# Reordering of DMA queues, expert-weight prefetch and first-block evacuation between the token mixer and the expert loop

A Trainium2 kernel in Tile, reviewed for correctness before it was run.

## The reference

~~~python
import math
import jax, jax.numpy as jnp
from jax import lax
import numpy as np
D_MODEL = 1024
BATCH = 1
SEQ = 1024
DEPTH = 1
PLE_DIM = 256
WIDTH_A = 1024
CONV_A = 3
WIDTH_B = 1024
CONV_B = 31
N_GROUPS = 4
EXPERTS_PER_GROUP = 8
N_EXPERTS = N_GROUPS * EXPERTS_PER_GROUP
TOP_K_IN_GROUP = 2
D_EXPERT = 512
ROW_BLOCK = 128
EPS = 1e-6
IN_COLS = 3 * WIDTH_A + 2 * WIDTH_B + 2 * D_MODEL
kernel_name = "hybrid_conv_conformer_hiermoe_ple"
def rmsnorm(x, g):
    xf = x.astype(jnp.float32)
    y = xf * lax.rsqrt(jnp.mean(xf * xf, axis=-1, keepdims=True) + EPS)
    return (y * g.astype(jnp.float32)).astype(x.dtype)
def layernorm(x, g, b):
    xf = x.astype(jnp.float32)
    mu = jnp.mean(xf, axis=-1, keepdims=True)
    var = jnp.mean(jnp.square(xf - mu), axis=-1, keepdims=True)
    y = (xf - mu) * lax.rsqrt(var + EPS)
    return (y * g.astype(jnp.float32) + b.astype(jnp.float32)).astype(x.dtype)
def causal_dwconv(u, w):
    k, c = w.shape
    return lax.conv_general_dilated(
        u, w.astype(u.dtype)[:, None, :], window_strides=(1,), padding=[(k - 1, 0)],
        dimension_numbers=("NWC", "WIO", "NWC"), feature_group_count=c)
def token_mixer(h, w_in, conv_a_w, w_out_a, conv_b_w, conv_b_b, ln_b_g, ln_b_b, w_out_b, b_gate, w_o):
    proj = h @ w_in
    cuts = [WIDTH_A, 2 * WIDTH_A, 3 * WIDTH_A, 3 * WIDTH_A + WIDTH_B, 3 * WIDTH_A + 2 * WIDTH_B]
    a_b, a_c, a_x, c_val, c_gate, gates = jnp.split(proj, cuts, axis=-1)
    y_a = (a_b * causal_dwconv(a_c * a_x, conv_a_w)) @ w_out_a
    u = c_val * jax.nn.sigmoid(c_gate)
    u = causal_dwconv(u, conv_b_w) + conv_b_b
    u = jax.nn.silu(layernorm(u, ln_b_g, ln_b_b))
    y_b = u @ w_out_b
    g = jax.nn.sigmoid(gates + b_gate)
    g_a, g_b = jnp.split(g, 2, axis=-1)
    return (g_a * y_a + g_b * y_b) @ w_o
def hierarchical_moe(h, w_rg, b_rg, w_re, b_re, w_gate, w_up, w_down):
    bsz, seq, d = h.shape
    t = bsz * seq
    hf = h.reshape(t, d)
    g_logits = (hf @ w_rg + b_rg).astype(jnp.float32)
    g_prob = jax.nn.softmax(g_logits, axis=-1)
    grp = jnp.argmax(g_logits, axis=-1).astype(jnp.int32)
    p_grp = jnp.take_along_axis(g_prob, grp[:, None], axis=-1)
    e_logits = (hf @ w_re + b_re).astype(jnp.float32).reshape(t, N_GROUPS, EXPERTS_PER_GROUP)
    e_logits = jnp.take_along_axis(e_logits, grp[:, None, None], axis=1)[:, 0]
    top_v, top_i = lax.top_k(e_logits, TOP_K_IN_GROUP)
    gate_w = jax.nn.softmax(top_v, axis=-1) * p_grp
    expert_id = grp[:, None] * EXPERTS_PER_GROUP + top_i.astype(jnp.int32)
    n_assign = t * TOP_K_IN_GROUP
    flat_e = expert_id.reshape(n_assign)
    flat_w = gate_w.reshape(n_assign)
    order = jnp.argsort(flat_e)
    sorted_e = flat_e[order]
    tok = order // TOP_K_IN_GROUP
    counts = jnp.bincount(flat_e, length=N_EXPERTS)
    padded = (counts + ROW_BLOCK - 1) // ROW_BLOCK * ROW_BLOCK
    start = jnp.cumsum(counts) - counts
    pad_end = jnp.cumsum(padded)
    pad_start = pad_end - padded
    dest = pad_start[sorted_e] + (jnp.arange(n_assign, dtype=jnp.int32) - start[sorted_e])
    n_blocks = -(-(n_assign + N_EXPERTS * (ROW_BLOCK - 1)) // ROW_BLOCK)
    buf = jnp.zeros((n_blocks * ROW_BLOCK, d), hf.dtype).at[dest].set(hf[tok])
    block_start = jnp.arange(n_blocks, dtype=jnp.int32) * ROW_BLOCK
    block_expert = jnp.minimum(jnp.searchsorted(pad_end, block_start, side="right"), N_EXPERTS - 1)
    def expert_block(args):
        xb, e = args
        a = xb @ w_gate[e]
        b = xb @ w_up[e]
        return (jax.nn.silu(a) * b) @ w_down[e]
    y_buf = lax.map(expert_block, (buf.reshape(n_blocks, ROW_BLOCK, d), block_expert)).reshape(-1, d)
    y = y_buf[dest] * flat_w[order][:, None].astype(hf.dtype)
    out = jax.ops.segment_sum(y, tok, num_segments=t)
    return out.reshape(bsz, seq, d)
def setup_inputs(seed: int = 0) -> dict:
    key = jax.random.key(seed)
    ks = jax.random.split(key, 32)
    n = lambda k, shape, s: jax.random.normal(k, shape, jnp.float32) * s
    L, D = DEPTH, D_MODEL
    return {
        "x": n(ks[0], (BATCH, SEQ, D), 1.0),
        "p": n(ks[1], (DEPTH, BATCH, SEQ, PLE_DIM), 1.0),
        "mix_norm_g": 1.0 + n(ks[2], (L, D), 0.02),
        "w_in": n(ks[3], (L, D, IN_COLS), D ** -0.5),
        "conv_a_w": n(ks[4], (L, CONV_A, WIDTH_A), CONV_A ** -0.5),
        "w_out_a": n(ks[5], (L, WIDTH_A, D), WIDTH_A ** -0.5),
        "conv_b_w": n(ks[6], (L, CONV_B, WIDTH_B), CONV_B ** -0.5),
        "conv_b_b": n(ks[7], (L, WIDTH_B), 0.02),
        "ln_b_g": 1.0 + n(ks[8], (L, WIDTH_B), 0.02),
        "ln_b_b": n(ks[9], (L, WIDTH_B), 0.02),
        "w_out_b": n(ks[10], (L, WIDTH_B, D), WIDTH_B ** -0.5),
        "b_gate": n(ks[11], (L, 2 * D), 0.02),
        "w_o": n(ks[12], (L, D, D), D ** -0.5),
        "ffn_norm_g": 1.0 + n(ks[13], (L, D), 0.02),
        "w_router_group": n(ks[14], (L, D, N_GROUPS), D ** -0.5),
        "b_router_group": n(ks[15], (L, N_GROUPS), 0.01),
        "w_router_expert": n(ks[16], (L, D, N_EXPERTS), D ** -0.5),
        "b_router_expert": n(ks[17], (L, N_EXPERTS), 0.01),
        "w_exp_gate": n(ks[18], (L, N_EXPERTS, D, D_EXPERT), D ** -0.5),
        "w_exp_up": n(ks[19], (L, N_EXPERTS, D, D_EXPERT), D ** -0.5),
        "w_exp_down": n(ks[20], (L, N_EXPERTS, D_EXPERT, D), D_EXPERT ** -0.5),
        "ple_norm_g": 1.0 + n(ks[21], (L, D), 0.02),
        "w_ple_gate": n(ks[22], (L, D, D), D ** -0.5),
        "w_ple_proj": n(ks[23], (L, PLE_DIM, D), PLE_DIM ** -0.5),
        "final_norm_g": 1.0 + n(ks[24], (D,), 0.02),
    }
def reference(x, p, mix_norm_g, w_in, conv_a_w, w_out_a, conv_b_w, conv_b_b, ln_b_g, ln_b_b,
              w_out_b, b_gate, w_o, ffn_norm_g, w_router_group, b_router_group, w_router_expert,
              b_router_expert, w_exp_gate, w_exp_up, w_exp_down, ple_norm_g, w_ple_gate, w_ple_proj,
              final_norm_g):
    for i in range(DEPTH):
        h = rmsnorm(x, mix_norm_g[i])
        x = x + token_mixer(h, w_in[i], conv_a_w[i], w_out_a[i], conv_b_w[i], conv_b_b[i],
                            ln_b_g[i], ln_b_b[i], w_out_b[i], b_gate[i], w_o[i])
        h = rmsnorm(x, ffn_norm_g[i])
        x = x + hierarchical_moe(h, w_router_group[i], b_router_group[i], w_router_expert[i],
                                 b_router_expert[i], w_exp_gate[i], w_exp_up[i], w_exp_down[i])
        hp = rmsnorm(x, ple_norm_g[i])
        x = x + jax.nn.sigmoid(hp @ w_ple_gate[i]) * (p[i] @ w_ple_proj[i])
    return rmsnorm(x, final_norm_g)
_drawn_inputs = setup_inputs
def setup_inputs(seed=0):
    import zlib
    import numpy as np
    out = dict(_drawn_inputs(seed))
    spreads = {}
    factors = {'conv_b_b': 3.19,
     'ln_b_g': 4.443,
     'ln_b_b': 10.896,
     'b_gate': 4.237,
     'b_router_group': 64.0,
     'b_router_expert': 20.176,
     'ple_norm_g': 64.0,
     'final_norm_g': 8.122,
     'ffn_norm_g': 3.361}
    for name, (base, spread) in spreads.items():
        noise = np.random.default_rng([zlib.crc32(name.encode()), seed]).standard_normal(out[name].shape)
        drawn = base * np.exp(spread * noise) if base else spread * noise
        out[name] = __import__('jax').numpy.asarray(drawn.astype(out[name].dtype))
    for name, factor in factors.items():
        out[name] = (out[name] * factor).astype(out[name].dtype)
    return out
~~~

## The kernel before

This version passed the check below.

Parts that the change does not touch are left out, as marked.

~~~python
from contextlib import ExitStack
import concourse.bass as bass
import concourse.tile as tile
from concourse import mybir
from concourse.bass_primitives_rust import RegisterHandles
from concourse._compat import with_exitstack
from concourse.expressions_rust import RuntimeValue
from concourse.masks import make_identity
F32 = mybir.dt.float32
F32R = mybir.dt.float32r
BF16 = mybir.dt.bfloat16
I32 = mybir.dt.int32
U32 = mybir.dt.uint32
AF = mybir.ActivationFunctionType
OP = mybir.AluOpType
AX = mybir.AxisListType
PSUM = bass.MemoryType.PSUM
DRAM = bass.MemoryType.DRAM
T = 1024
D = 1024
NT = 8
KT = 8
KB = 31
NE = 32
DE = 512
CAP = 1024
EPS = 1e-6
ROOT = D ** -0.5
OOB = 1 << 20
NOV = 30
HOLE = (0, 1)
LAST = (8, 20, 32)
PROJ = 16
CUT = 7
PLATE = 2
AHEAD = 5
PASSES = ((0, 0), (0, 1), (1, 0))
PARTS = 4
RETIRE = 42
SIZES = (18, 19, 21, 22)
A0, A1, A2, B1, B2, B3 = range(6)
KINDS = {
    "L": (((32, A0),),),
    "N": (((64, A0),),),
# ... lines 45 to 50 left out
FIXED = 3
SLOTS = "NLLLNSNSNBLXNLMLALLNBNLLNMLLNLSL"
UNITS = [(s, blocks) for s, k in enumerate(SLOTS) for blocks in KINDS[k]]
ROWS = [sum(r for blocks in KINDS[k] for r, _ in blocks) for k in SLOTS]
BY_SIZE = sorted(range(FIXED, 32), key=lambda s: -ROWS[s])
@with_exitstack
def layer_kernel(ctx: ExitStack, tc: tile.TileContext, A, out, dbg=None):
    nc = tc.nc
    w_in = A["w_in"][0]
    dram = ctx.enter_context(tc.tile_pool(name="dram", bufs=1, space=DRAM))
    const = ctx.enter_context(tc.tile_pool(name="const", bufs=1))
    pairs = ctx.enter_context(ExitStack())
    psum = pairs.enter_context(tc.tile_pool(name="psum", bufs=1, space=PSUM))
    u_dram = dram.tile([8, 128, T], F32, name="u_dram")
    mixa_dram = dram.tile([8, 128, T], F32, name="mixa_dram")
    gb_dram = dram.tile([8, 128, T], F32, name="gb_dram")
    x2_dram = dram.tile([T, D], F32, name="x2_dram")
    h2_dram = dram.tile([T, D], F32, name="h2_dram")
    y_dram = dram.tile([2 * T, D], F32, name="y_dram")
    table = dram.tile([NE * CAP, 2], I32, name="table")
    def tpsum():
        return psum.tile([128, 512], F32, name="tp", bufs=2)
    def mpsum():
        return psum.tile([128, 2, 512], F32, name="mm", bufs=3)
    def flat(t):
        return t.rearrange("p a b -> p (a b)")
    def row_bcast(src, pool, name, eng):
        t = pool.tile([128, D], F32, name=name, bufs=1)
        eng.dma_start(t, bass.AP(tensor=src.tensor, offset=src.offset, ap=[[0, 128], [1, D]]))
        return t
    def split(h, l, src):
# ... lines 82 to 91 left out
    ident = const.tile([128, 128], F32, name="ident")
    make_identity(nc, ident)
    mhalf = const.tile([128, 8], F32, name="mhalf")
    nc.gpsimd.memset(mhalf, -0.5)
    ones_col = const.tile([128, 1], F32, name="ones_col")
    nc.vector.memset(ones_col, 1.0)
    NV = 7
    V_MG, V_CB, V_LG, V_LB, V_GA, V_GB, V_PG = range(NV)
    gcol = const.tile([128, 8], F32, name="gcol")
    def vec(i, k):
        return vecs[:, i * 8 + k:i * 8 + k + 1]
    wtok = const.tile([128, NT, 2], F32, name="wtok")
    slots = const.tile([1, 2, NE], I32, name="slots")
    idx0 = const.tile([128, 2], I32, name="idx0")
    idxf = const.tile([128, 6, FIXED, 2], I32, name="idxf")
    idx = const.tile([128, 6, NE, 2], I32, name="idx")
    place = const.tile([NE, NE], F32, name="place")
    cap_row = const.tile([1, NE], F32, name="cap_row")
    srow = const.tile([1, 2, NE], F32, name="srow")
    iota_s = const.tile([1, NE], F32, name="iota_s")
    ovi = const.tile([1, 2 * NOV + 1], I32, name="ovi")
    const.tile([128, 104], F32, name="pad")
    big = ctx.enter_context(tc.tile_pool(name="big", bufs=1))
    mix = ctx.enter_context(ExitStack())
    front = mix.enter_context(ExitStack())
    wrawp = front.enter_context(tc.tile_pool(name="wrawp", bufs=3))
    wring = front.enter_context(tc.tile_pool(name="wring", bufs=2))
    vecs = wring.tile([128, NV * 8], F32, name="vecs", bufs=1)
    cw = wring.tile([128, 8, 34], F32, name="cw", bufs=1)
    wring.tile([128, 184], F32, name="padw", bufs=1)
    bufA = [big.tile([128, 2048], F32R, name=f"a{i}") for i in range(8)]
    bufB = [big.tile([128, 2048], F32R, name=f"b{i}") for i in range(8)]
    hT = [[a[:, i * T:(i + 1) * T] for a in bufA] for i in range(2)]
    Y = [[b[:, i * T:(i + 1) * T] for b in bufB] for i in range(2)]
    def wchunk(src, c0, load_only=False):
        raw = wrawp.tile([128, KT, 128], F32, name="wraw")
        nc.sync.dma_start(raw, src[:, c0:c0 + 128].rearrange("(k p) n -> p k n", p=128))
        wh = wring.tile([128, KT, 128], F32R, name="wh")
        wl = wring.tile([128, KT, 128], F32R, name="wl")
# ... lines 131 to 145 left out
    with tc.tile_pool(name="s0", bufs=1, side="right") as s0:
        vrow = s0.tile([NV * 8, 128], F32, name="vrow")
        crow = s0.tile([34, D], F32, name="crow")
        small = [("mix_norm_g", V_MG, 1), ("conv_b_b", V_CB, 1), ("ln_b_g", V_LG, 1), ("ln_b_b", V_LB, 1),
                 ("b_gate", V_GA, 2), ("ple_norm_g", V_PG, 1)]
        xs, first = [], []
        for tb in range(NT):
            if tb == 4:
                first = [wchunk(w_in, (4 - i) * D, load_only=True) for i in range(2)]
            xt = s0.tile([128, D], F32, name=f"xt{tb}")
            nc.sync.dma_start(xt, A["x"][0, tb * 128:(tb + 1) * 128, :])
            xs.append(xt)
            if tb == 0:
                for n, i, m in small:
                    nc.scalar.dma_start(vrow[i * 8:(i + m) * 8, :], A[n][0].rearrange("(k p) -> k p", p=128))
                nc.scalar.activation(s0.tile([128, 1], F32, name="warm"), mhalf[:, 0:1], AF.Square)
        sq = s0.tile([128, D], F32, name="sq")
        def norm_rows(hf):
            for tb in range(hf * 4, hf * 4 + 4):
                ss = s0.tile([128, 1], F32, name="ss", bufs=4)
# ... lines 166 to 169 left out
                rs = s0.tile([128, 1], F32, name="rs", bufs=4)
                rstd_of(rs, ss)
                nc.vector.tensor_scalar(xs[tb], xs[tb], rs, None, op0=OP.mult)
        def hT_rows(hf, ks):
            cols = slice(hf * 512, (hf + 1) * 512)
            for k in ks:
                tp = tpsum()
                for j in range(4):
                    nc.tensor.transpose(tp[:, j * 128:(j + 1) * 128], xs[hf * 4 + j][:, k * 128:(k + 1) * 128], ident)
                nc.scalar.activation(hT[0][k][:, cols], tp, AF.Copy, scale=vec(V_MG, k))
                nc.vector.scalar_tensor_tensor(hT[1][k][:, cols], tp, vec(V_MG, k), hT[0][k][:, cols].bitcast(F32),
                                               op0=OP.mult, op1=OP.subtract)
        fps = []
        with tc.manual_schedule(engines={mybir.EngineType.Pool, mybir.EngineType.DVE, mybir.EngineType.Activation}):
# ... lines 184 to 188 left out
            nc.vector.tensor_copy(vecs, tp[:, :NV * 8])
            split(*first[0])
            fps += [mpsum() for _ in range(2)]
            hT_rows(0, range(2))
            split(*first[1])
            hT_rows(0, range(2, KT))
            nc.vector.tensor_copy(gcol, vecs[:, V_PG * 8:V_PG * 8 + 8])
            for i in range(2):
                proj_half(first[i], fps[i], hT, 0)
            norm_rows(1)
            hT_rows(1, range(KT))
# ... lines 200 to 203 left out
    for i in range(2):
        proj_half(first[i], fps[i], hT, 1)
    with tc.tile_pool(name="s1", bufs=2) as s1:
        for cb in range(8):
            pg = proj(w_in, 4 * D + cb * 128, hT) if cb else flat(fps[0])
            sg = s1.tile([128, T], F32, name="tmp", bufs=2)
            nc.scalar.activation(sg, pg, AF.Sigmoid)
            pv = proj(w_in, 3 * D + cb * 128, hT) if cb else flat(fps[1])
            u = s1.tile([128, KB - 1 + T], F32, name="u")
            nc.gpsimd.memset(u[:, :KB - 1], 0.0)
            nc.vector.tensor_tensor(u[:, KB - 1:], pv, sg, op=OP.mult)
            acc = s1.tile([128, T], F32, name="acc")
            nc.scalar.activation(acc, u[:, :T], AF.Identity, scale=cw[:, cb, 0:1], bias=vec(V_CB, cb))
            pc = proj(w_in, D + cb * 128, hT)
            cx = s1.tile([128, T], F32, name="tmp", bufs=2)
            nc.scalar.activation(cx, pc, AF.Copy)
            px = proj(w_in, 2 * D + cb * 128, hT)
            m = s1.tile([128, 32 + T], F32, name="m", bufs=1)[:, :2 + T]
            nc.gpsimd.memset(m[:, :2], 0.0)
            nc.vector.tensor_tensor(m[:, 2:], px, cx, op=OP.mult)
            c3 = s1.tile([128, T], F32, name="c3", bufs=1)
# ... lines 225 to 235 left out
    rt = mix.enter_context(tc.tile_pool(name="rt", bufs=1, side="right"))
    wr = rt.tile([128, KT, 40], F32, name="wr")
# ... lines 238 to 240 left out
    fcol = rt.tile([128, KT], F32, name="fcol")
    nc.gpsimd.dma_start(fcol, A["ffn_norm_g"][0].rearrange("(k p) -> p k", p=128))
    nc.gpsimd.tensor_tensor(wr, wr, fcol[:, :, None].to_broadcast([128, KT, 40]), op=OP.mult)
    fill = rt.tile([128, 64], I32, name="fill")
# ... lines 245 to 247 left out
    pay = rt.tile([128, NT, 2, 2], I32, name="pay")
# ... lines 249 to 251 left out
    iota_e = rt.tile([128, NE], F32, name="iota_e")
    nc.gpsimd.iota(iota_e, pattern=[[1, NE]], base=0, channel_multiplier=0, allow_small_or_imprecise_dtypes=True)
    nc.gpsimd.tensor_copy(iota_s, iota_e[0:1])
    iota_r = rt.tile([128, 64], F32, name="iota_r")
    nc.gpsimd.iota(iota_r, pattern=[[1, 64]], base=0, channel_multiplier=0, allow_small_or_imprecise_dtypes=True)
    payf = rt.tile([128, NT, 2], F32, name="payf")
    nc.gpsimd.iota(payf, pattern=[[128, NT], [0, 2]], base=-OOB, channel_multiplier=1,
                   allow_small_or_imprecise_dtypes=True)
    firsts = rt.tile([64, 2], F32, name="firsts")
    tri = rt.tile([128, 128], BF16, name="tri")
# ... lines 262 to 264 left out
    ones_f = rt.tile([NE, NE], F32, name="ones_f")
    nc.gpsimd.memset(ones_f, 1.0)
    ones_b = rt.tile([128, 128], BF16, name="ones_b")
    nc.gpsimd.memset(ones_b, 1.0)
    br = rt.tile([128, 40], F32, name="br")
# ... lines 270 to 274 left out
    bias = rt.tile([NE, NE], F32, name="bias")
# ... lines 276 to 278 left out
    rank_row = rt.tile([NE, NE], F32, name="rank_row")
# ... lines 280 to 283 left out
    e_col = rt.tile([NE, 1], F32, name="e_col")
    nc.gpsimd.iota(e_col, pattern=[[0, 1]], base=0, channel_multiplier=1, allow_small_or_imprecise_dtypes=True)
    nc.gpsimd.memset(idx[64:, 5], OOB)
    acum = rt.tile([128, NE], BF16, name="acum")
    nc.gpsimd.memset(acum, 0.0)
    with tc.tile_pool(name="s2", bufs=2) as s2:
        def gate(c0, vi, ob):
            p = proj(w_in, c0 + ob * 128, hT)
            g = s2.tile([128, T], F32, name="g")
            nc.scalar.activation(g, p, AF.Sigmoid, bias=vec(vi, ob))
            return g
        def token_stat(acc, name):
# ... lines 296 to 298 left out
            st = s2.tile([128, 32], F32, name=name, bufs=1)[:, :8]
            nc.vector.tensor_scalar(st, tp[:, :8], 1.0 / D, None, op0=OP.mult)
            return st
        def token_bcast(st, name):
            b = s2.tile([128, T], F32, name=name, bufs=1)
# ... lines 304 to 310 left out
        def u_tile(cb):
            ut = s2.tile([128, T], F32, name="ut", bufs=2)
            nc.scalar.dma_start(ut, u_dram[cb])
            return ut
        def branch_a(ob):
            g = gate(5 * D, V_GA, ob)
            pa = proj(A["w_out_a"][0], ob * 128, Y)
            ma = s2.tile([128, T], F32, name="ma")
            nc.vector.tensor_tensor(ma, pa, g, op=OP.mult)
            nc.gpsimd.dma_start(mixa_dram[ob], ma)
        stat = s2.tile([128, T], F32, name="stat", bufs=1)
# ... lines 322 to 332 left out
        for cb in range(8):
# ... lines 334 to 337 left out
            else:
                nc.scalar.activation(ut, ut, AF.Square)
                nc.vector.tensor_tensor(stat, stat, ut, op=OP.add)
        rs = token_stat(stat, "var")
        rstd_of(rs, rs)
        rsb = token_bcast(rs, "rsb")
        for ob in range(8):
            g = gate(6 * D, V_GB, ob)
            nc.gpsimd.dma_start(gb_dram[ob], g)
        S = Y
# ... lines 348 to 353 left out
        M = [a.rearrange("p (i k t) -> p i k t", i=2, k=KT) for a in bufA]
        for ob in range(8):
            pb = proj(A["w_out_b"][0], ob * 128, S)
            ma = s2.tile([128, T], F32, name="ma")
            nc.scalar.dma_start(ma, mixa_dram[ob])
            g = s2.tile([128, T], F32, name="g")
# ... lines 360 to 364 left out
    E = mybir.EngineType
    hand = ctx.enter_context(ExitStack())
    hand.enter_context(tc.manual_schedule(engines={E.PE, E.Activation, E.DVE, E.SP}))
    WO = Y
    for k in range(KT):
        raw = wrawp.tile([128, D], F32, name="wraw")
        nc.sync.dma_start(raw, A["w_o"][0, k * 128:(k + 1) * 128, :])
        split(WO[0][k], WO[1][k], raw)
    front.close()
    mpw = ctx.enter_context(tc.tile_pool(name="mpw", bufs=1))
    s4 = mix.enter_context(tc.tile_pool(name="s4", bufs=2))
    s4x = mix.enter_context(tc.tile_pool(name="s4x", bufs=3))
    gf = row_bcast(A["ffn_norm_g"][0], s4, "gf", nc.sync)
    scat = []
    def mm_units(act, w, nk, done, halves=False):
        ps, units = [], []
        def unit(k, i, a, b, hf):
            if not ps or halves and (k, i) == (0, 0):
                ps.append(mpsum())
            nc.tensor.matmul(ps[-1][:, hf], act(a, k), w(b, k)[:, hf * 512:(hf + 1) * 512],
                             start=(k == 0 and i == 0), stop=(k == nk - 1 and i == 2))
            if (k, i) == (nk - 1, 2) and (halves or hf == 1):
                done(ps[-1], hf) if halves else done(ps[-1])
        order = [(k, i, hf) for k in range(nk) for i in range(3) for hf in range(2)]
        if halves:
            order.sort(key=lambda t: t[2])
        return [lambda k=k, i=i, hf=hf: unit(k, i, *PASSES[i], hf) for k, i, hf in order]
    xin = {}
    on_rows, last = {}, []
    due = []
    clock = [0]
    def tick(units):
        for u in units:
            while due and due[0][0] <= clock[0]:
                due.pop(0)[1]()
            u()
            clock[0] += 1
    def later(n, f):
        due.append((clock[0] + n, f))
        due.sort(key=lambda t: t[0])
    def stats():
        return [s4.tile([128, n], F32, name=i, bufs=2) for i, n in (("ss", 2), ("rs", 1))]
    def square(x2, cols, ss):
        nc.scalar.activation(s4.tile([128, D], BF16, name="sq", bufs=1)[:, cols], x2[:, cols], AF.Square, scale=ROOT,
                             accum_out=ss)
    def rows_done(tb, ps):
        x2 = xin.pop(tb)
        nc.vector.tensor_tensor(x2, flat(ps), x2, op=OP.add)
        x2_store(tb, x2)
        ss, rs = stats()
        square(x2, slice(0, D), ss[:, 0:1])
        rstd_of(rs, ss[:, 0:1])
        R = {"h2T": s4.tile([128, KT, 128], F32, name="h2T", bufs=1)}
        at = (8, 18, 33)
        later(at[0], lambda: (route_transpose(x2, R, 0), route_transpose(x2, R, 4), h2_store(tb, x2, rs)))
        later(at[1], lambda: route_logits(tpsum(), R, range(KT)))
        later(at[1] + .1, lambda: route_top(tb, rs, R))
        later(at[2], lambda: route_rank(tb, R))
        later(at[2] + .1, lambda: route_weights(tb, R))
        for f in on_rows.get(tb, ()):
            f()
    def last_rows(tb):
        x2, R = xin.pop(tb), {}
        ss, rs = stats()
        def half_done(ps, hf):
            cols = slice(hf * 512, hf * 512 + 512)
            nc.vector.tensor_tensor(x2[:, cols], ps[:, hf], x2[:, cols], op=OP.add)
            square(x2, cols, ss[:, hf:hf + 1])
            if hf == 0:
                nc.gpsimd.tensor_scalar(ss[:, 0:1], ss[:, 0:1], EPS, None, op0=OP.add)
                later(12, lambda: R.update(h2T=s4.tile([128, KT, 128], F32, name="h2T", bufs=1)))
                later(12.1, lambda: route_transpose(x2, R, 0))
                later(18, lambda: route_logits(mpsum()[:, 0], R, range(4)))
            else:
                nc.gpsimd.tensor_tensor(rs, ss[:, 0:1], ss[:, 1:2], op=OP.add)
                nc.gpsimd.tensor_tensor(rs, rs, mhalf[:, 0:1], op=OP.pow)
                route_transpose(x2, R, 4, split=True)
                h2_store(tb, x2, rs)
                route_logits(None, R, range(4, KT))
                load(HOLE[1])
                route_top(tb, rs, R)
                route_rank(tb, R)
                route_weights(tb, R)
                last.append(lambda: x2_store(tb, x2))
        return half_done
    def x2_store(tb, x2):
        cols = slice(tb * 128, (tb + 1) * 128)
        nc.sync.dma_start(x2_dram[cols, :], x2)
        if dbg is not None and "x2" in dbg:
            nc.sync.dma_start(dbg["x2"][cols, :], x2)
    def route_transpose(x2, R, k0, split=False):
        tp, h2T = transpose4(x2, k0 * 128), R["h2T"]
        n = 2 if split else 4
        nc.scalar.activation(h2T[:, k0:k0 + n, :], tp[:, :n], AF.Copy)
        if split:
            nc.vector.tensor_copy(h2T[:, k0 + n:k0 + 4, :], tp[:, n:])
    def h2_store(tb, x2, rs):
        h2 = s4.tile([128, D], F32, name="h2", bufs=1)
        nc.vector.scalar_tensor_tensor(h2, x2, rs, gf, op0=OP.mult, op1=OP.mult)
        nc.sync.dma_start(h2_dram[tb * 128:(tb + 1) * 128, :], h2)
    def route_logits(tp, R, ks):
        tp = R.setdefault("lg", tp)
        for k in ks:
            nc.tensor.matmul(tp[:, :40], R["h2T"][:, k, :], wr[:, k, :], start=(k == 0), stop=(k == KT - 1))
    def route_top(tb, rs, R):
        lg = s4.tile([128, 40], F32, name="lg")
        nc.vector.scalar_tensor_tensor(lg, R["lg"][:, :40], rs, br, op0=OP.mult, op1=OP.add)
        gm = s4.tile([128, 8], F32, name="gm8")
        nc.vector.max(gm, lg[:, :8])
        gi = s4.tile([128, 8], U32, name="gi8")
        nc.vector.max_index(gi, gm, lg[:, :8])
        sm = s4.tile([128, 8], F32, name="sm")
        nc.vector.tensor_copy(sm[:, 0:1], gi[:, 0:1])
        pen = s4.tile([128, 4], F32, name="pen")
        nc.vector.tensor_scalar(pen, iota_e[:, :4], sm[:, 0:1], -1.0e30, op0=OP.not_equal, op1=OP.mult)
        sel = s4.tile([128, 4, 8], F32, name="sel")
# ... lines 481 to 483 left out
        em = s4.tile([128, 8], F32, name="em8")
        nc.vector.max(em, sel)
        ei = s4.tile([128, 8], U32, name="ei8")
        nc.vector.max_index(ei, em, sel)
        ef = s4.tile([128, 2], F32, name="ef")
        nc.vector.tensor_copy(ef, ei[:, 0:2])
        oh = s4.tile([128, 2, NE], F32, name="oh")
        for k in range(2):
            nc.vector.tensor_scalar(oh[:, k], iota_e, ef[:, k:k + 1], None, op0=OP.is_equal)
        a = s4.tile([128, NE], BF16, name="a")
        nc.vector.tensor_tensor(a, oh[:, 0], oh[:, 1], op=OP.add)
        R.update(oh=oh, a=a, ef=ef, sm=sm, gm=gm, em=em, x=lg)
    def route_weights(tb, R):
# ... lines 497 to 499 left out
        eg = s4.tile([128, 8], F32, name="eg")
# ... lines 501 to 505 left out
    def place_firsts(tb, oh, tp):
        rk = s4.tile([128, 2], F32, name="rk")
        nc.vector.tensor_copy(rk[:, 0:1], tp[:, 0:1])
        nc.vector.tensor_tensor(rk[:, 1:2], oh[:, 0, 0:1], oh[:, 1, 0:1], op=OP.add)
        at = s4.tile([128, 64], F32, name="at")
# ... lines 511 to 515 left out
        else:
            later(9, lambda: place_sum(tb, at))
    def place_sum(tb, at):
        tp = tpsum()[:64, :2]
# ... lines 520 to 524 left out
        else:
            nc.vector.scalar_tensor_tensor(idx0[:64], tp, float(OOB), firsts, op0=OP.add, op1=OP.add)
            first.append(gather(XG[0][:ROWS[0]], idx0[:ROWS[0]]))
    def route_rank(tb, R):
        oh, a, ef = R["oh"], R["a"], R["ef"]
# ... lines 530 to 533 left out
        pos = s4.tile([128, 2], F32, name="pos")
        scr = s4.tile([128, NE], F32, name="scr")
# ... lines 536 to 538 left out
        dst = s4.tile([128, 2], I32, name="dst")
        nc.vector.scalar_tensor_tensor(dst, pos, float(NE), ef, op0=OP.mult, op1=OP.add)
        for k in range(2):
# ... lines 542 to 544 left out
            for o in scat:
                tc.declare_no_dep(st.ins, o.ins, reason="each assignment has a row of its own")
            scat.append(st)
        nc.vector.tensor_tensor(acum, acum, a, op=OP.add)
    cnt = s4.tile([NE, NE], F32, name="cnt", bufs=1)
    def counts():
# ... lines 551 to 553 left out
        key = s4.tile([NE, NE], F32, name="key", bufs=1)
        nc.vector.scalar_tensor_tensor(key, cnt, 32.0, bias, op0=OP.mult, op1=OP.add)
        col = s4.tile([NE, 3], F32, name="col", bufs=1)
# ... lines 557 to 563 left out
    def slot_rows(col):
# ... lines 565 to 568 left out
        nc.vector.tensor_copy(srow.rearrange("p i s -> p (i s)"), tp[0:1, :2 * NE])
    tv = table.rearrange("(c e) j -> c e j", e=NE)
    tiles = {}
    def tile_of(name, dt=F32):
        if tiles.get(name, (None, None))[1] is not dt:
            tiles[name] = ((mpw if name[0] in "cd" else big).tile([128, 2048], dt, name=name), dt)
        return tiles[name][0]
    XP = (mybir.EngineType.SP,)
    ORDER = list(range(6 * NE + 4))
# ... lines 578 to 588 left out
    def load_raw(raw, src, nk):
        return nc.sync.dma_start(raw.rearrange("p (k n) -> p k n", k=nk), src.rearrange("(k p) n -> p k n", p=128))
    ids = {**{e: e for e in range(FIXED)}, NE: NE}
    def load(n=1, after=None, last=6 * NE):
        for _ in range(n):
            if free and ORDER and free[0][0] == "d" and ORDER[0] >= RETIRE:
                free.pop(0)
            if not free or not ORDER or ORDER[0] >= last:
                return
            q = ORDER.pop(0)
# ... lines 599 to 605 left out
            if after is not None:
                tc.add_manual_dep(ld.ins, after.ins.name,
                                  mybir.DependencyInfo(mybir.DependencyClass.Sync, mybir.DependencyReason.DATA),
                                  reason="few loads under way at once, for the gathers' sake")
                after = None
            loads.append(ld)
    gone = set()
    def release(q):
        if q not in gone:
            gone.add(q)
            free.append(held[q])
    def wpart(q):
        return tile_of(held[q]).rearrange("p (k n) -> p k n", k=4 if q % 6 < 4 and q < 6 * NE else 2)
    xg2 = mpw.tile([128, D], F32, name="xg2")
    XG = [tile_of("c2")[:, :D], tile_of("c2")[:, D:], xg2]
    nc.gpsimd.memset(tile_of("c2"), 0.0)
    nc.gpsimd.memset(xg2, 0.0)
    def gather(xg, ix):
        return nc.gpsimd.indirect_dma_start(out=xg, out_offset=None, in_=h2_dram,
                                            in_offset=bass.IndirectOffsetOnAxis(ap=ix[:, 0:1], axis=0),
                                            bounds_check=T - 1, oob_is_err=False)
    n = []
    def sizes_load(e):
        v = nc.values_load(slots[:, 0, e:e + 1], engines=(E.Pool,), min_val=0, max_val=T)
        n.append(v)
    def on(v, *engines):
        regs = v.val
        return RuntimeValue.of_register_unchecked(RegisterHandles([regs[g] for g in engines]), min_val=0, max_val=T)
    first = []
    for i in range(NT):
        on_rows[i] = [lambda i=i: load(0 if i == NT - 1 else 1 if i else 4)]
    def x_in(tb):
        if tb < NT:
            xin[tb] = s4x.tile([128, D], F32, name="x2")
            nc.sync.dma_start(xin[tb], A["x"][0, tb * 128:(tb + 1) * 128, :])
    x_in(0)
    for tb in range(NT):
        x_in(tb + 1)
        if tb == NT - 1:
            for i in LAST:
                later(i, load)
        if tb == NT - 1:
            tick(mm_units(lambda a, k: M[tb][:, a, k], lambda b, k: WO[b][k], KT, last_rows(tb), halves=True))
        else:
            tick(mm_units(lambda a, k: M[tb][:, a, k], lambda b, k: WO[b][k], KT,
                          lambda ps, tb=tb: rows_done(tb, ps)))
    def first_rows():
        nc.sync.dma_start(idx[:, :3], tv[:384].rearrange("(j p) e c -> p j e c", p=128))
        nc.sync.dma_start(idx[:, 3:5], tv[64:320].rearrange("(j p) e c -> p j e c", p=128))
        nc.sync.dma_start(idx[:64, 5], tv[320:384])
        nc.gpsimd.tensor_copy(idxf[:, 0], idx[:, 0, :FIXED])
        for i in range(1, FIXED):
            gather(XG[i][:ROWS[i]], idxf[:ROWS[i], 0, i])
        nc.gpsimd.tensor_copy(idxf[:, 1:], idx[:, 1:, :FIXED])
    assert not due
    load(1, first[0])
    load(HOLE[0])
    slot_rows(counts())
    first_rows()
    last[0]()
    load()
    nc.scalar.activation(s4.tile([128, 24], F32, name="warm", bufs=1)[:, :1], mhalf[:, 0:1], AF.Silu)
    mix.close()
    pairs.close()
    banks = ctx.enter_context(tc.tile_pool(name="banks", bufs=1, space=PSUM))
    def bank(name):
        return banks.tile([128, 512], F32, name=name)
    mp = ctx.enter_context(tc.tile_pool(name="mp", bufs=1))
    def xtile(dt=F32):
        return mp.tile([128, 2048], dt, name="xt", bufs=3)
    hids = [mp.tile([128, 512], F32, name=f"hid{j}") for j in range(2)]
    for _ in range(3):
        xtile()
    ys = mp.tile([128, 2 * D], F32, name="ys")
    ix2 = mp.tile([128, 2], I32, name="ix2")
    novp = mp.tile([1, 1], I32, name="novp")
    ov_s = mp.tile([1, 4, NOV], F32, name="ov_s")
    nb = mp.tile([1, 1, NE], F32, name="nb")
    cums = [mp.tile([1, NE], F32, name=f"cum{i}") for i in range(2)]
# ... lines 685 to 688 left out
    def scatter(y, ix):
        st = nc.gpsimd.indirect_dma_start(out=y_dram, out_offset=bass.IndirectOffsetOnAxis(ap=ix[:, 1:2], axis=0),
                                          in_=y, in_offset=None, bounds_check=2 * T - 1, oob_is_err=False)
        for o in ysc:
            tc.declare_no_dep(st.ins, o.ins, reason="each assignment has a row of its own")
        ysc.append(st)
    def pose(xg, xt, r, names=("x0", "x1"), by=(nc.vector.tensor_copy, nc.scalar.copy)):
        per = min(512 // r, KT)
        for i in range(KT // per):
# ... lines 698 to 726 left out
    class Wide:
        r = 128
        def __init__(self, x, ix, q):
# ... lines 730 to 733 left out
            self.h = hids[turn("hid") % 2]
        def mm(self, o, x, w, first, last):
            for i, (a, b) in enumerate(PASSES):
                nc.tensor.matmul(o, x[a], w[b], start=first and i == 0, stop=last and i == 2)
        def gate_up(self, k, j, w):
            self.mm(self.b[j], [self.x[:, a, k] for a in range(2)], w, k == 0, k == KT - 1)
# ... lines 740 to 751 left out
        def store(self):
            i = turn("y") % 2
            y = ys[:, i * D:(i + 1) * D]
            nc.scalar.copy(y[:, :512], self.d[0])
            nc.vector.tensor_copy(y[:, 512:], self.d[1])
            freeb.extend(self.names)
            scatter(y, self.ix)
    class Rows:
# ... lines 760 to 807 left out
        def store(self):
# ... lines 809 to 814 left out
            for c, d in enumerate(self.d):
                (nc.scalar.copy if c < len(self.d) // 2 else nc.vector.tensor_copy)(self.y[:, c * n:(c + 1) * n], d)
            self.give()
            if r < 128 and self.own is None and ROWS[self.q // 6] == r and self.q < 6 * (NE - 2):
                by_few(r, on(n_of(self.q // 6), E.Pool), lambda r: scatter(self.y[:r], self.ix[:r]))
            else:
                scatter(self.y, self.ix)
# ... lines 822 to 838 left out
    def places(e, r, b):
        if (e, b) == (0, A0):
            return idx0[:r]
        return (idxf if e < FIXED else idx)[:r, b, e]
    cum_of = []
    def sizes(step):
# ... lines 845 to 848 left out
    def sizes0():
# ... lines 850 to 856 left out
        while sft < NE:
# ... lines 858 to 860 left out
            sft *= 2
        cum_of.append(cum)
    def sizes1(le, eq):
        cum = cum_of[0]
# ... lines 865 to 885 left out
    def gathers(u):
# ... lines 887 to 890 left out
        for r, b in bs:
            xg = XG[turn("xg") % 3]
            if u >= FIXED:
                if r < 128 and ROWS[e] == r:
                    by_few(r, on(n[e], E.Pool), lambda r: gather(xg[:r], places(e, r, b)))
                else:
                    gather(xg[:r], places(e, r, b))
            blocks[u].append([r, xg, None, places(e, r, b), 6 * e])
    def poses(u, *by):
        if u < len(UNITS):
            t = None
# ... lines 902 to 949 left out
    def bcast_load(t, src):
        nc.sync.dma_start(t, bass.AP(tensor=src.tensor, offset=src.offset, ap=[[0, 128], [1, D]]))
    def x_load(tb):
        nc.sync.dma_start(x3_of(tb), x2_dram[tb * 128:(tb + 1) * 128, :])
    GW = {}
    def gate_split(c):
# ... lines 956 to 965 left out
    def p_load():
        wp["w"], wp["p"] = take(), take()
        load_raw(wp["w"], A["w_ple_proj"][0], 2)
        nc.sync.dma_start(wp["p"].rearrange("p (b n) -> p b n", b=NT), A["p"][0, 0].rearrange("(b p) n -> p b n", p=128))
    def p_pose(k):
        for b in (0, 4):
# ... lines 972 to 974 left out
    def p_rows(tb, names=("x0", "x1")):
# ... lines 976 to 979 left out
        for k in range(2):
            for hf in range(2):
                nc.tensor.matmul(ps[hf], pT[:, k, tb * 128:(tb + 1) * 128], w[:, k, hf * 512:(hf + 1) * 512],
                                 start=(k == 0), stop=(k == 1))
        nc.scalar.copy(PT[tb][:, :512], ps[0])
        nc.vector.tensor_copy(PT[tb][:, 512:], ps[1])
    def pt_take():
# ... lines 987 to 1000 left out
    def p_free(t):
        free.append(next(k for k, v in tiles.items() if v[0] is wp[t]))
    def p_release(i):
        for at, t in ((3, "p"), (11 - PLATE, "pT"), (11 - PLATE, "w")):
            if i == at and (t == "p" or not PLATE):
                p_free(t)
    idx_f = ys[:, 1536:1920].rearrange("p (j c e) -> p j c e", j=6, c=2)
    idx_fT = ys[:, :1536].rearrange("p (j t) -> p j t", j=12)[:NE]
    def idx_posed():
        f = idx_f.rearrange("p j c e -> p (j c) e")
        for i in range(3):
            tp = bank(("p2", "p3", "p4")[i])
            for j in range(4):
                nc.tensor.transpose(tp[:NE, j * 128:(j + 1) * 128], f[:, 4 * i + j], ident)
            nc.vector.tensor_copy(idx_fT[:, 4 * i:4 * i + 4], tp[:NE].rearrange("p (j t) -> p j t", j=4))
    def idx_placed():
        tp = bank("h")
        for i in range(12):
            nc.tensor.matmul(tp[:, i * NE:(i + 1) * NE], idx_fT[:, i], place, start=True, stop=True)
        nc.vector.tensor_copy(idx.rearrange("p j s c -> p j c s"),
                              tp[:, :12 * NE].rearrange("p (j c s) -> p j c s", j=6, c=2))
    for e in range(3):
        gathers(e)
    nc.vector.tensor_copy(idx_f, idx.rearrange("p j e c -> p j c e"))
    load(17)
    poses(0, (nc.scalar.copy, nc.vector.tensor_copy))
    start(0)
    gate_up(0, range(4))
    for e in range(4):
        sizes_load(e)
    gate_up(0, range(4, KT))
    idx_posed()
    idx_placed()
    poses(1)
    for u, (e, _) in enumerate(UNITS):
        first, last = (UNITS[u + i][0] != e if 0 <= u + i < len(UNITS) else True for i in (-1, 1))
        if first and e + 4 < NE:
            sizes_load(e + 4)
        if first and e == NE - 4:
            nov = nc.values_load(ovi[0:1, 2 * NOV:], engines=(E.PE, E.Activation, E.DVE, E.SP), min_val=0, max_val=NOV)
        gathers(u + 3)
# ... lines 1042 to 1044 left out
        if u:
            gate_up(u, range(4, 8))
        if last:
            for c in range(4):
                release(6 * e + c)
            load(4)
        for b in blocks[u]:
            b.act()
        gate_up(u + 1, range(3), 7)
        for i, b in enumerate(blocks[u]):
            b.hpose()
            if i == 0:
                gate_up(u + 1, (3,), 9)
        if first and e in SIZES:
            sizes(SIZES.index(e))
        if u + 2 < len(UNITS) and UNITS[u + 1][0] != UNITS[u + 2][0]:
            for c in range(2):
                release(6 * UNITS[u + 1][0] + c)
            load(2)
        if last:
            p_step(e - PROJ)
        down(u)
        for b in blocks[u]:
            b.store()
        poses(u + 2)
        if last:
            release(6 * e + 4)
            release(6 * e + 5)
            p_take(e - PROJ)
            p_release(e - PROJ)
            if e == NE - 3:
                tails = [tile_of("c2")]
                nc.sync.dma_start(x3_of(0), x2_dram[:128, :])
            load(6)
        if e == NE - 2:
            load(2, last=6 * NE + 4)
    nc.vector.tensor_copy(novp, ovi[0:1, 2 * NOV:])
    novp = nc.values_load(novp, engines=(E.Pool,), min_val=0, max_val=NOV)
# ... lines 1083 to 1088 left out
    with tc.If(nov > 0):
        with ExitStack() as ifs:
            for i in range(NOV):
# ... lines 1092 to 1094 left out
                ro = nc.values_load(ovi[0:1, NOV + i:NOV + i + 1], engines=XP, min_val=0, max_val=CAP - 128)
                nc.sync.dma_start(ix2, tv[bass.ds(ro, 128), bass.ds(eo, 1), :].rearrange("p e j -> p (e j)"))
                nc.gpsimd.memset(XE, 0.0)
                gather(XE, ix2)
# ... lines 1099 to 1113 left out
    XW = [xtile(F32R).rearrange("p (a k t) -> p a k t", a=2, k=KT) for _ in range(2)]
    MAIN, EXTRA = ("p0", "p1"), ("p2", "p3")
    FULL, HALVES = (slice(0, D),), (slice(0, 512), slice(512, D))
    def y_load(tb, parts=FULL):
        for cols in parts:
            for k in range(2):
                nc.sync.dma_start(y_of(tb, k)[:, cols], y_dram[k * T + tb * 128:k * T + (tb + 1) * 128, cols])
    def square(dst, src, ss):
        nc.scalar.activation(dst, src, AF.Square, scale=ROOT, accum_out=ss)
    def combine(tb, cols=FULL[0]):
        x3 = x3_of(tb)[:, cols]
        for k in range(2):
            nc.vector.scalar_tensor_tensor(x3, y_of(tb, k)[:, cols], wtok[:, tb, k:k + 1], x3,
                                           op0=OP.mult, op1=OP.add)
        if dbg is not None and "x3" in dbg:
            nc.gpsimd.dma_start(dbg["x3"][tb * 128:(tb + 1) * 128, cols], x3)
    def small_tile(name, n=1):
        return mp.tile([128, n], F32, name=name, bufs=3)
# ... lines 1132 to 1145 left out
    def gate_out(tb, ps, hfs=range(2)):
        cols = slice(hfs[0] * 512, hfs[-1] * 512 + 512)
        x3, pt = x3_of(tb)[:, cols], PT[tb][:, cols]
        for hf in hfs:
            nc.scalar.activation(sg[:, hf * 512:(hf + 1) * 512], ps[hf], AF.Sigmoid, scale=rsn[tb])
        nc.vector.tensor_tensor(pt, pt, sg[:, cols], op=OP.mult)
        nc.vector.tensor_tensor(x3, x3, pt, op=OP.add)
        return x3, pt
    y_load(0, HALVES)
    load(2, last=6 * NE + 4)
    nc.sync.dma_start(x3_of(1), x2_dram[128:256, :])
    y_load(1)
    bcast_load(gl(), A["final_norm_g"])
# ... lines 1159 to 1170 left out
    for tb in range(NT - 1):
        if prev:
            x3, pt = gate_out(tb - 1, prev)
            ss, rs = small_tile("ssf"), small_tile("rsf")
            square(sg, x3, ss)
            rstd_of(rs, ss)
        if tb + 3 < NT:
            y_load(tb + 3)
# ... lines 1179 to 1186 left out
        if prev:
            nc.vector.scalar_tensor_tensor(pt, x3, rs, gl(), op0=OP.mult, op1=OP.mult)
            nc.sync.dma_start(out[0, (tb - 1) * 128:tb * 128, :], pt)
        if tb == 0:
            combine(2)
# ... lines 1192 to 1201 left out
    cuts = ((0, 512), (512, 768), (768, 1024))
    ss, rs = small_tile("ssl", 3), small_tile("rsl")
    x3, pt = x3_of(tb), PT[tb]
    for i, (a, b) in enumerate(cuts):
# ... lines 1206 to 1213 left out
        if i == 0:
            nc.vector.scalar_tensor_tensor(qt, y3, rq, gl(), op0=OP.mult, op1=OP.mult)
            nc.sync.dma_start(out[0, (tb - 1) * 128:tb * 128, :], qt)
        square(sg[:, a:b], x3[:, a:b], ss[:, i:i + 1])
        nc.vector.tensor_tensor(x3[:, a:b], x3[:, a:b], gl()[:, a:b], op=OP.mult)
        if i == 1:
            nc.vector.tensor_tensor(ss[:, 0:1], ss[:, 0:1], ss[:, 1:2], op=OP.add)
    nc.vector.tensor_tensor(ss[:, 0:1], ss[:, 0:1], ss[:, 2:3], op=OP.add)
    rstd_of(rs, ss[:, 0:1])
    rows = slice(tb * 128, (tb + 1) * 128)
    nc.scalar.activation(pt[:, :512], x3[:, :512], AF.Copy, scale=rs)
# ... lines 1225 to 1227 left out
_INS = ["x", "p", "mix_norm_g", "w_in", "conv_a_w", "w_out_a", "conv_b_w", "conv_b_b", "ln_b_g", "ln_b_b", "w_out_b",
        "b_gate", "w_o", "ffn_norm_g", "w_router_group", "b_router_group", "w_router_expert", "b_router_expert",
        "w_exp_gate", "w_exp_up", "w_exp_down", "ple_norm_g", "w_ple_gate", "w_ple_proj", "final_norm_g"]
def kernel(**inputs):
# ... lines 1232 to 1236 left out
    for name in _INS:
        a = np.ascontiguousarray(inputs[name])
        arrays[f"in_{name}_dram"] = a
        aps[name] = nc.dram_tensor(f"in_{name}_dram", a.shape, mybir.dt.from_np(a.dtype), kind="ExternalInput").ap()
    out = nc.dram_tensor("out_0_dram", (1, T, D), F32, kind="ExternalOutput").ap()
# ... lines 1242 to 1246 left out
~~~

## The change

The change shortens the gap between the last mixer row block and the first expert. All remaining weight tiles of the fixed experts are queued on the SP queue in one burst, early in the last row block. The latency-critical transfers (last `h2` and `x2` stores, index-table reads) move to the ACT queue so that they do not sit behind those loads. The first expert block's transposes are evacuated by DVE alone, and the DVE copy that needs the index table moves behind the first half of that expert's gate/up matmuls.

~~~diff
--- before.py
+++ after.py
@@ -27,10 +27,9 @@
 EPS = 1e-6
 ROOT = D ** -0.5
 OOB = 1 << 20
 NOV = 30
-HOLE = (0, 1)
-LAST = (8, 20, 32)
+LAST = 20
 PROJ = 16
 CUT = 7
 PLATE = 2
 AHEAD = 5
@@ -389,9 +388,9 @@
         if halves:
             order.sort(key=lambda t: t[2])
         return [lambda k=k, i=i, hf=hf: unit(k, i, *PASSES[i], hf) for k, i, hf in order]
     xin = {}
-    on_rows, last = {}, []
+    on_rows = {}
     due = []
     clock = [0]
     def tick(units):
         for u in units:
@@ -438,31 +437,30 @@
             else:
                 nc.gpsimd.tensor_tensor(rs, ss[:, 0:1], ss[:, 1:2], op=OP.add)
                 nc.gpsimd.tensor_tensor(rs, rs, mhalf[:, 0:1], op=OP.pow)
                 route_transpose(x2, R, 4, split=True)
-                h2_store(tb, x2, rs)
+                h2_store(tb, x2, rs, nc.scalar)
+                x2_store(tb, x2, nc.scalar)
                 route_logits(None, R, range(4, KT))
-                load(HOLE[1])
                 route_top(tb, rs, R)
                 route_rank(tb, R)
                 route_weights(tb, R)
-                last.append(lambda: x2_store(tb, x2))
         return half_done
-    def x2_store(tb, x2):
+    def x2_store(tb, x2, eng=nc.sync):
         cols = slice(tb * 128, (tb + 1) * 128)
-        nc.sync.dma_start(x2_dram[cols, :], x2)
+        eng.dma_start(x2_dram[cols, :], x2)
         if dbg is not None and "x2" in dbg:
             nc.sync.dma_start(dbg["x2"][cols, :], x2)
     def route_transpose(x2, R, k0, split=False):
         tp, h2T = transpose4(x2, k0 * 128), R["h2T"]
         n = 2 if split else 4
         nc.scalar.activation(h2T[:, k0:k0 + n, :], tp[:, :n], AF.Copy)
         if split:
             nc.vector.tensor_copy(h2T[:, k0 + n:k0 + 4, :], tp[:, n:])
-    def h2_store(tb, x2, rs):
+    def h2_store(tb, x2, rs, eng=nc.sync):
         h2 = s4.tile([128, D], F32, name="h2", bufs=1)
         nc.vector.scalar_tensor_tensor(h2, x2, rs, gf, op0=OP.mult, op1=OP.mult)
-        nc.sync.dma_start(h2_dram[tb * 128:(tb + 1) * 128, :], h2)
+        eng.dma_start(h2_dram[tb * 128:(tb + 1) * 128, :], h2)
     def route_logits(tp, R, ks):
         tp = R.setdefault("lg", tp)
         for k in ks:
             nc.tensor.matmul(tp[:, :40], R["h2T"][:, k, :], wr[:, k, :], start=(k == 0), stop=(k == KT - 1))
@@ -641,29 +639,25 @@
     x_in(0)
     for tb in range(NT):
         x_in(tb + 1)
         if tb == NT - 1:
-            for i in LAST:
-                later(i, load)
+            later(LAST, lambda: load(8))
         if tb == NT - 1:
             tick(mm_units(lambda a, k: M[tb][:, a, k], lambda b, k: WO[b][k], KT, last_rows(tb), halves=True))
         else:
             tick(mm_units(lambda a, k: M[tb][:, a, k], lambda b, k: WO[b][k], KT,
                           lambda ps, tb=tb: rows_done(tb, ps)))
     def first_rows():
-        nc.sync.dma_start(idx[:, :3], tv[:384].rearrange("(j p) e c -> p j e c", p=128))
-        nc.sync.dma_start(idx[:, 3:5], tv[64:320].rearrange("(j p) e c -> p j e c", p=128))
-        nc.sync.dma_start(idx[:64, 5], tv[320:384])
+        nc.scalar.dma_start(idx[:, :3], tv[:384].rearrange("(j p) e c -> p j e c", p=128))
+        nc.scalar.dma_start(idx[:, 3:5], tv[64:320].rearrange("(j p) e c -> p j e c", p=128))
+        nc.scalar.dma_start(idx[:64, 5], tv[320:384])
         nc.gpsimd.tensor_copy(idxf[:, 0], idx[:, 0, :FIXED])
         for i in range(1, FIXED):
             gather(XG[i][:ROWS[i]], idxf[:ROWS[i], 0, i])
         nc.gpsimd.tensor_copy(idxf[:, 1:], idx[:, 1:, :FIXED])
     assert not due
-    load(1, first[0])
-    load(HOLE[0])
     slot_rows(counts())
     first_rows()
-    last[0]()
     load()
     nc.scalar.activation(s4.tile([128, 24], F32, name="warm", bufs=1)[:, :1], mhalf[:, 0:1], AF.Silu)
     mix.close()
     pairs.close()
@@ -1020,13 +1014,13 @@
         nc.vector.tensor_copy(idx.rearrange("p j s c -> p j c s"),
                               tp[:, :12 * NE].rearrange("p (j c s) -> p j c s", j=6, c=2))
     for e in range(3):
         gathers(e)
-    nc.vector.tensor_copy(idx_f, idx.rearrange("p j e c -> p j c e"))
     load(17)
-    poses(0, (nc.scalar.copy, nc.vector.tensor_copy))
+    poses(0, (nc.vector.tensor_copy, nc.vector.tensor_copy))
     start(0)
     gate_up(0, range(4))
+    nc.vector.tensor_copy(idx_f, idx.rearrange("p j e c -> p j c e"))
     for e in range(4):
         sizes_load(e)
     gate_up(0, range(4, KT))
     idx_posed()
~~~

## The check

The check is the build for the chip, then a run in the instruction-level simulator with its race detector on. The run must end, and the outputs must be finite and agree with the reference within bounds. The ways it can end:

A. it passes
B. a data race: two accesses to the same memory (SBUF, PSUM or DRAM) that nothing orders, a PSUM bank conflict among them
C. a semaphore race: a wait that different increments can meet, or an increment or clear that is not ordered with a wait and can change what the wait sees
D. deadlock or hang: instructions wait on each other for ever, whether the build finds the cycle, the simulator stops, or the run times out
E. NaN or inf turns up in an output or on the way
F. wrong values: finite, but they differ from the reference by more than the check allows
G. a read of memory that was never written or still holds another tile's data, or an access out of bounds
H. the build refuses the kernel: no space, an operand or instruction that the hardware rules do not allow, or a check of the builder such as low-precision accumulation
I. the chip stops the program with an error

## The review, before the run

**Load counts and the fixed experts (most consequential).** `on_rows` issues 4 loads at block 0 and 1 at each of blocks 1 to 6, which is 10. `later(LAST, lambda: load(8))` brings the total to 18, and 6·`FIXED` is 18. Assuming the hidden lines leave the head of `ORDER` in sequence, every load before the counts exist belongs to experts 0 to 2. Those have static ids in `ids`. The 19th load is the bare `load()` after `slot_rows(counts())`. It is the first that needs a run-time expert id, and it follows `slot_rows` in program order. `free`, `ORDER` and `held` are consumed in the same sequence as before, so each part keeps its tile.

**Tiles overwritten while still read.** The burst fires at unit 20 of 48. If three `c`/`d` tiles are free, it targets `b0` to `b7`. Half 1 of the matmuls (units 24 to 47) still reads `WO` in the `b` tiles and `M[7]` in `a7`. `tile_of` makes a new tile under the old tag, so its first write waits for every accessor of the old tile, later matmuls included. The old code had the same pattern, because its loads at units 8 and 20 also met tiles in use.

**Can the SP queue block anything the matmuls need?** SP runs in program order, so a stalled load holds everything behind it.
- `rows_done(6)` runs at clock 335. `x2_store(6)` is issued there and `h2_store(6)` at 343.
- The burst comes at 336 + 20 = 356, after both, and `x_in(7)` is earlier still.
- Between the burst and `load()`, SP has nothing else, because the last stores and index reads moved to `nc.scalar`.
- The loads wait for PE units up to 47, and none of those waits for SP or for the late ACT DMAs. No cycle.
- A late ACT DMA that shares a DMA semaphore lane with a load could only be delayed.

**ACT queue.** Its order is the half-1 square, the `h2T` copy, the `h2` store, the `x2` store, `route_weights`, the index loads, then the Silu warm-up. The index loads wait for the Pool table scatters. Those need `pay` and DVE's `dst`, never a later ACT instruction. `h2_store` waits for DVE's `scalar_tensor_tensor`, whose `rs` comes from Pool. No cycle.

**DRAM ordering.** `h2_dram` rows 896 to 1023 are now written from ACT. The gathers follow in program order, and the DRAM tile tracks the dependency whichever queue is used. The same holds for `x2_dram` and its later readers. `declare_no_dep` covers only scatter against scatter. SP and ACT DMAs already ran side by side in `s2`.

**`due` bookkeeping.** The entries in the last block reach 377 (`route_logits` at 359 + 18), and units run to clock 383. `assert not due` holds.

**The moved `idx_f` copy.** It writes `ys[:, 1536:1920]`. Visible code writes `ys` only in `idx_posed` and in the stores, both later. It still precedes `idx_posed()`, which reads it, and `idx_placed()`, which overwrites `idx`. PE's first four `gate_up` steps do not depend on it.

**`poses(0, ...)`.** `nc.vector.tensor_copy` replaces `nc.scalar.copy` with the same arguments. It is an exact fp32 copy out of PSUM.

**Removed names.** The visible uses of `HOLE` and `last[0]` are gone, and so is `load(1, first[0])`. `first.append` still has its list. `after` is now an unused option; the dependency it carried limited traffic and was not needed for correctness.

**Space and numerics.** No tile grows, no pool changes, and the arithmetic is the same.

**Least trust:** the burst `load(8)` together with the following `load()`. It relies on exactly 18 static loads and on hidden lines of `load` and `slot_rows`. The count works out exactly, which closes the doubt as far as the shown code allows.

Chances: A 0.84, B 0.03, C 0.02, D 0.06, E 0.01, F 0.01, G 0.02, H 0.01, I 0.00.

Forecast: A.

## The result

The version passed the check. It also gave the right result on a Trainium2 chip.

## An earlier try

An earlier version of this change read memory that it had not written, or went out of bounds:

~~~text
RuntimeError: Attempt to read data for sbuf tensor slots_81 (id: 11) accessed memory that's uninitialized
~~~

From that version to this one:

~~~diff
--- before.py
+++ after.py
@@ -634,19 +634,19 @@
         on_rows[i] = [lambda i=i: load(0 if i == NT - 1 else 1 if i else 4)]
     def x_in(tb):
         if tb < NT:
             xin[tb] = s4x.tile([128, D], F32, name="x2")
             nc.sync.dma_start(xin[tb], A["x"][0, tb * 128:(tb + 1) * 128, :])
     x_in(0)
     for tb in range(NT):
         x_in(tb + 1)
         if tb == NT - 1:
-            later(LAST, lambda: load(9))
+            later(LAST, lambda: load(8))
         if tb == NT - 1:
             tick(mm_units(lambda a, k: M[tb][:, a, k], lambda b, k: WO[b][k], KT, last_rows(tb), halves=True))
         else:
             tick(mm_units(lambda a, k: M[tb][:, a, k], lambda b, k: WO[b][k], KT,
                           lambda ps, tb=tb: rows_done(tb, ps)))
     def first_rows():
         nc.scalar.dma_start(idx[:, :3], tv[:384].rearrange("(j p) e c -> p j e c", p=128))
         nc.scalar.dma_start(idx[:, 3:5], tv[64:320].rearrange("(j p) e c -> p j e c", p=128))
         nc.scalar.dma_start(idx[:64, 5], tv[320:384])
~~~

## Which parts matter

Each of these was run through the same check:

- the change without its part at lines 653 to 655 (from `nc.sync.dma_start(idx[:, :3], tv[:384].rearrange("(j p) e c -> p j e c`) of the kernel before: passed the check

## Why

**The load count against the run-time ids.** This place decides the case. `on_rows[i] = [lambda i=i: load(0 if i == NT - 1 else 1 if i else 4)]` runs through `rows_done` for blocks 0 to 6: 4 + 6 × 1 = 10 loads. `later(LAST, lambda: load(8))` makes 18, which is 6 × `FIXED`. Taken in sequence, those are the six parts of each of experts 0 to 2, whose ids are fixed in `ids = {**{e: e for e in range(FIXED)}, NE: NE}`.

A later expert's id must come from the routing result. The bare `load()` after `slot_rows(counts())` is the nineteenth, and there the result has been computed.

The earlier try had `load(9)`. Nothing else differs, and the simulator stopped with `Attempt to read data for sbuf tensor slots_81 (id: 11) accessed memory that's uninitialized`. So the ninth load of the burst is what brings in a read of `slots` before its writer. A dependency tracker can make a read wait only for a write placed earlier in the code. Here the write comes later, so nothing could hold the read back.

That failure also shows that `free` still had a tile at the ninth load. `if not free or not ORDER or ORDER[0] >= last:` therefore did not cut the burst short of 18. The line of `load` that would read `slots` is among those left out.

**Loads into tiles still in use.** The burst is issued before unit 20 of the last block, at clock 7 × 48 + 20 = 356. Units 24 to 47 still read `M[7]` and `WO`, which live in the `a` and `b` tiles. `tile_of` allocates again under the same tag, so the first write into the slot waits for the accesses to the old tile. SP, kept in program order, may stall there. What it waits for is matmuls up to clock 383, and those need no later SP instruction: `x_in(7)` and the stores of block 6 precede the burst.

**The queue of the index reads.** The run with that part undone, the three reads back on `nc.sync`, passed. They then sit behind the burst on SP and the result is still right. Moving them to `nc.scalar` is therefore not needed for correctness, and neither placement closes a cycle. Whether it saves time is not shown.

**The last stores on ACT.** `h2_store(tb, x2, rs, nc.scalar)` precedes `route_rank` and the gathers in the code. `h2_dram` and `x2_dram` are tiles of the `dram` pool, so their readers wait for the write itself, whichever engine issued it. A gather placed before the last `h2` store could have read rows never written; that was not run.

**The moved `idx_f` copy.** `nc.vector.tensor_copy(idx_f, idx.rearrange("p j e c -> p j c e"))` still comes before `idx_posed()`, which transposes `idx_f`, and before `idx_placed()`, which overwrites `idx`. Placed after the first, the transposes would read a part of `ys` that no shown line has written by then; placed after the second, it would copy the permuted table. Neither was run.

**The evacuation of `poses(0, ...)`.** Both entries are now `nc.vector.tensor_copy`. Only the engine changes.

**Not settled.** The number of entries in `free` is in lines left out. No run isolates the burst's place at 20, the moved copy, the stores on ACT, or the dropped `after` dependency.

## On a chip

This version also gave the right result on a Trainium2 chip, so the remaining doubt is timing, inputs or branches (such as `tc.If(nov > 0)`) that those runs did not meet. The Trainium skill page "DMA: Bandwidth & Descriptors" says that DMAs issued from SP and ACT share the same 16 engines and that only a completion semaphore orders them, so moving transfers between these queues is safe only through the waits built from the tile dependencies.

## The review in hindsight

The forecast of A was right. The step that decided it was the count: "the total to 18, and 6·`FIXED` is 18", followed by "The 19th load is the bare `load()` after `slot_rows(counts())`. It is the first that needs a run-time expert id". The earlier try confirms exactly that boundary, since one load more read `slots` unwritten. The review also named the right place of least trust.

One flaw is real. The slip that goes with that place is a read of unwritten memory, yet G got 0.02 while D got 0.06, after each cycle that the review looked at had been ruled out. The review also did not remark that `load` returns silently when `free` is empty, so that its 18 was only an upper limit from the visible lines. The early return `if not free or not ORDER or ORDER[0] >= last:` shows this. Fewer loads would have been safe for the static ids, so the conclusion stands.

## What to carry to other kernels

When a prefetch is moved ahead of the code that computes its addresses, count the prefetches over all trips and find the first one that needs a run-time value. Here 18 passed and 19 read an unwritten tile. Dependency tracking does not rescue a read placed before its writer in the code. Moving a DMA to another queue needs a check that the new queue's order closes no cycle; here the index reads passed on either queue.
